# Two-layer encoder with four mixing branches and gated feed-forward

A Trainium2 kernel in Tile, and a series of changes to it. Each change is traced through the code, then its result is given.

The kernel splits each streamed weight block and the activation it multiplies into float32r high and low parts and adds three matmuls per product into PSUM banks `A` and `B`. A Python model, `Clock`, estimates engine times. The main loop uses it to interleave the matmul `items` of two token tiles with generator `chains` that normalise, run attention, gate and merge. Flags, bank holds and the model's times fix the order in which the code issues instructions, and Tile turns the resulting reads and writes into semaphores. Weights stream through 4 `RAW` buffers into 10 `WHI`/`WLO` pairs, and a pair is reused after both token tiles have used it.

## The inputs

The reference program's inputs, by name, type and shape:

~~~text
x: float32 [1, 256, 1024]
mem: float32 [1, 256, 1024]
norm_mix_g: float32 [2, 1024]
norm_mem_g: float32 [2, 1024]
w_in: float32 [2, 1024, 2304]
w_gate: float32 [2, 1024, 4096]
ret_decay_fwd: float32 [2, 4]
ret_decay_bwd: float32 [2, 4]
ret_norm_g: float32 [2, 256]
pool_w: float32 [2, 4, 64, 64]
pool_scale: float32 [2, 256]
na_q_norm_g: float32 [2, 64]
na_k_norm_g: float32 [2, 64]
na_rpb: float32 [2, 4, 15, 31]
mem_q_norm_g: float32 [2, 64]
mem_k_norm_g: float32 [2, 64]
w_mem_kv: float32 [2, 1024, 512]
w_branch: float32 [2, 4, 256, 1024]
w_out: float32 [2, 1024, 1024]
norm_ffn_g: float32 [2, 1024]
w_ffn_in: float32 [2, 1024, 5632]
w_ffn_out: float32 [2, 2816, 1024]
~~~

## The kernel

This version passes the check below.

~~~python
from contextlib import ExitStack
import numpy as np
import concourse.bass as bass
import concourse.tile as tile
from concourse import mybir
from concourse._compat import with_exitstack
F32 = mybir.dt.float32
F32R = mybir.dt.float32r
AF = mybir.ActivationFunctionType
ALU = mybir.AluOpType
AX = mybir.AxisListType
P = 128
D = 1024
KD = D // P
S = 256
NT = S // P
DEPTH = 2
BW = 256
NH = 4
HD = 64
FF = 2816
NJ = FF // 256
EPS = 1e-6
NEG = -1e30
GRID_W = 64
WIN_R, WIN_C = 8, 16
NS = 10
NR = 4
LEAD = 7
MAX_LAG = 8
WARM = 6.6
WINDOW = (6, 4, 1.5, 0.4)
VERBOSE = False
BRANCHES = (2, 3, 0, 1)
class Engine:
    def __init__(self, real, clock, name):
        self.real, self.clock, self.name = real, clock, name
    def __getattr__(self, op):
        f = getattr(self.real, op)
        def call(*args, **kw):
            outs = [kw[k] for k in ("out", "accum_out") if kw.get(k) is not None]
            ins = [v for k, v in kw.items() if k not in ("out", "accum_out")]
            rest = list(args)
            if "out" not in kw:
                outs.append(rest.pop(0))
            self.clock.enter(self.name, op, outs, [v for v in ins + rest if isinstance(v, bass.AP)], kw)
            return f(*args, **kw)
        return call
class Clock:
    LATENCY = 0.12
    def __init__(self):
        self.at = dict.fromkeys(("PE", "ACT", "DVE", "POOL", "SP", "DMA"), 0.6)
        self.reads, self.writes = {}, {}
        self.mark = 0.0
        self.column = None
    @property
    def now(self):
        return self.at["PE"]
    def cost(self, eng, op, outs, ins, kw):
        n = max([x.free_size() for x in outs[-1:] + ins[:1]])
        if eng == "PE":
            o = outs[0]
            n = o.free_size() * (2 if self.now < WARM else 1)
            if op == "transpose":
                return n * 0.84e-3
            if ins[0].dtype == F32R:
                return n * 0.416e-3 + 0.003
            half = o.partition_size() == HD and o.base_partition()
            if o.partition_size() == HD:
                pair, self.column = self.column, None if half else n
                if half and pair == n:
                    return 0.02
            return max(n, 128) * 1.67e-3
        if eng == "ACT":
            return 0.1 + n * 0.83e-3 + 0.1 * (kw.get("accum_out") is not None) + 0.04 * isinstance(kw.get("scale"), bass.AP)
        if eng == "POOL":
            return 0.3 + 0.17 * n
        if op in ("tensor_copy", "tensor_scalar", "tensor_scalar_mul", "tensor_scalar_add", "memset"):
            return 0.07 + n * 0.55e-3
        return 0.07 + n * 1.05e-3 + 0.05 * (op == "scalar_tensor_tensor")
    def span(self, x):
        (stride, parts), *free = x.ap
        if x.space == bass.MemoryType.PSUM:
            return x.tensor.name, 0, P, 0, 1
        p, lo = divmod(x.offset, stride)
        return x.tensor.name, p, p + parts, lo, lo + sum((n - 1) * s for s, n in free) + 1
    def last(self, table, x, skip=None):
        key, p0, p1, lo, hi = self.span(x)
        return max([e for q0, q1, l, h, e, who in table.get(key, ())
                    if q0 < p1 and p0 < q1 and l < hi and lo < h and who != skip], default=-1.0)
    def note(self, table, x, end, eng):
        key, p0, p1, lo, hi = self.span(x)
        old = [r for r in table.get(key, ()) if r[4] > end - 60 and not (p0 <= r[0] and r[1] <= p1 and lo <= r[2] and r[3] <= hi)]
        table[key] = old + [(p0, p1, lo, hi, end, eng)]
    def enter(self, eng, op, outs, ins, kw):
        ins = [x for x in ins if x.space != bass.MemoryType.DRAM]
        outs = [x for x in outs if x.space != bass.MemoryType.DRAM]
        skip = "PE" if eng == "PE" else None
        t = max([self.last(self.writes, x) + self.LATENCY for x in ins]
                + [self.last(self.reads, x, eng) + self.LATENCY for x in ins if x.space == bass.MemoryType.PSUM]
                + [max(self.last(self.writes, x, skip), self.last(self.reads, x, skip)) + self.LATENCY for x in outs] + [self.at[eng]])
        if op == "dma_start":
            self.at[eng] = t + 0.48
            t = max(self.at["DMA"], t + 1.1) + (outs + ins)[0].nbytes() / 360e3
            self.at["DMA"] = t
            end = t + 0.9
        else:
            end = self.at[eng] = t + self.cost(eng, op, outs, ins, kw)
        for x in ins:
            self.note(self.reads, x, end, eng)
        for x in outs:
            self.note(self.writes, x, end, eng)
        self.mark = max(self.mark, end)
class Timed:
    def __init__(self, nc, clock):
        for attr, name in (("tensor", "PE"), ("scalar", "ACT"), ("vector", "DVE"), ("gpsimd", "POOL"), ("sync", "SP")):
            setattr(self, attr, Engine(getattr(nc, attr), clock, name))
@with_exitstack
def tile_encoder(ctx: ExitStack, tc: tile.TileContext, a: dict, out: bass.AP):
    clock = Clock()
    nc = Timed(tc.nc, clock)
    sb = ctx.enter_context(tc.tile_pool(name="sb", bufs=1))
    pp = ctx.enter_context(tc.tile_pool(name="pp", bufs=1, space=bass.MemoryType.PSUM))
    def st(shape, dt, name):
        return sb.tile(shape, dt, tag=name, name=name)
    def unit(name):
        return st([P, 512], F32, name)
    A = [pp.tile([P, 512], F32, tag=f"A{i}", name=f"A{i}") for i in range(4)]
    B = [pp.tile([P, 512], F32, tag=f"B{i}", name=f"B{i}") for i in range(2)]
    C = [pp.tile([P, 512], F32, tag=f"C{i}", name=f"C{i}") for i in range(2)]
    RAW = [st([P, 1024], F32, f"raw{i}") for i in range(NR)]
    WHI = [st([P, 1024], F32R, f"whi{i}") for i in range(NS)]
    WLO = [st([P, 1024], F32R, f"wlo{i}") for i in range(NS)]
    HHI = [st([P, KD, P], F32R, f"hhi{t}") for t in range(NT)]
    HLO = [st([P, KD, P], F32R, f"hlo{t}") for t in range(NT)]
    BHI = [st([P, 2, S], F32R, f"bhi{i}") for i in range(4)]
    BLO = [st([P, 2, S], F32R, f"blo{i}") for i in range(4)]
    X = [st([P, D], F32, f"x{t}") for t in range(NT)]
    XN = [st([P, D], F32, f"xn{t}") for t in range(NT)]
    GT = st([P, D], F32, "gt")
    GT2 = st([P, D], F32, "gt2")
    QK = [unit(f"qk{i}") for i in range(5)]
    LS = st([P, 2, 2, S], F32R, "ls")
    RS = st([P, 2, 2, S], F32R, "rs")
    RL = st([P, 2, S], F32R, "rl")
    SC = [unit(f"sc{i}") for i in range(2)]
    PT = [unit(f"pt{i}") for i in range(2)]
    MEM = [st([P, D], F32, f"mem{t}") for t in range(NT)]
    DD = [MEM[i // 2][:, (i % 2) * 512:(i % 2 + 1) * 512] for i in range(4)]
    BI2 = XN
    BI = [XN[i // 2][:, (i % 2) * 512:(i % 2 + 1) * 512] for i in range(4)]
    W = [unit(f"w{i}") for i in range(6)]
    ident_gain = st([P, P + 3 * DEPTH * KD], F32, "ident_gain")
    ident = ident_gain[:, :P]
    GAIN = [[ident_gain[:, P + (3 * l + i) * KD:P + (3 * l + i + 1) * KD] for i in range(3)] for l in range(DEPTH)]
    rope = st([P, NT, 2, HD], F32, "rope")
    rgb = st([P, BW], F32, "rgb")
    lg = st([P, 16], F32, "lg")
    cols = st([P, 6 + 2 * HD], F32, "cols")
    colg = cols[:, 0:6]
    poolw = cols[:, 6:].rearrange("p (r c) -> p r c", r=2)
    rms = st([P, 3 * NT], F32, "rms")
    RH, RF, RM = ([rms[:, NT * i + t:NT * i + t + 1] for t in range(NT)] for i in range(3))
    mhalf = st([P, 8], F32, "mhalf")
    NSM = 12
    small = [st([P, 8], F32, f"sm{i}") for i in range(NSM)]
    sm_next = [0]
    def sm():
        sm_next[0] += 1
        return small[sm_next[0] % NSM]
    slots = []
    def rows(w, k0, n, c0, c1):
        return w[k0 * P:(k0 + n) * P, c0:c1].rearrange("(k p) c -> p k c", p=P)
    def add_block(w, c0):
        for q in range(4):
            slots.append((rows(w, 2 * q, 2, c0, c0 + 512), (2, 512)))
    for l in range(DEPTH):
        add_block(a["w_in"][l], 1280)
        add_block(a["w_in"][l], 1792)
        add_block(a["w_in"][l], 0)
        add_block(a["w_in"][l], 512)
        for q in range(2):
            slots.append((rows(a["w_in"][l], 4 * q, 4, 1024, 1280), (4, 256)))
        for n in BRANCHES:
            for blk in range(2):
                add_block(a["w_gate"][l], n * D + blk * 512)
                if n == BRANCHES[0] and blk == 0:
                    add_block(a["w_mem_kv"][l], 0)
            for blk in range(2):
                slots.append((rows(a["w_branch"][l, n], 0, 2, blk * 512, blk * 512 + 512), (2, 512)))
        for blk in range(2):
            add_block(a["w_out"][l], blk * 512)
        def ffn_in(j):
            w = a["w_ffn_in"][l].rearrange("k (g c) -> k g c", g=2)
            for q in range(4):
                src = w[2 * q * P:(2 * q + 2) * P, :, j * 256:(j + 1) * 256]
                slots.append((src.rearrange("(k p) g c -> p k g c", p=P), (2, 2, 256)))
        def ffn_out(j):
            for blk in range(2):
                slots.append((rows(a["w_ffn_out"][l], 2 * j, 2, blk * 512, blk * 512 + 512), (2, 512)))
        for j in range(NJ):
            ffn_in(j)
            if j >= 3:
                ffn_out(j - 3)
        for j in range(NJ - 3, NJ):
            ffn_out(j)
    n_slots = len(slots)
    HALVES = [slice(c * 512, (c + 1) * 512) for c in range(2)]
    state = {"dma": 0, "hi": 0, "lo": 0, "free": 0, "urgent": 0}
    done_slots = set()
    def shaped(t, dims):
        if len(dims) == 2:
            return t.rearrange("p (a b) -> p a b", b=dims[1])
        return t.rearrange("p (a b c) -> p a b c", b=dims[1], c=dims[2])
    def issue_dmas(n=NR):
        while state["dma"] < min(n_slots, state["lo"] + n):
            j = state["dma"]
            src, dims = slots[j]
            dst = shaped(RAW[j % NR], dims)
            if len(dims) == 2:
                nc.sync.dma_start(out=dst, in_=src)
            else:
                for k in range(dims[0]):
                    nc.sync.dma_start(out=dst[:, k], in_=src[:, k])
            state["dma"] += 1
    def split_hi():
        j = state["hi"]
        nc.scalar.copy(WHI[j % NS], RAW[j % NR])
        state["hi"] += 1
    def split_lo():
        j = state["lo"]
        for o in HALVES if j < 3 else [slice(None)]:
            nc.vector.tensor_sub(WLO[j % NS][:, o], RAW[j % NR][:, o], WHI[j % NS][:, o].bitcast(F32))
        state["lo"] += 1
        issue_dmas()
    def soon(t, slack=0.4):
        return t <= clock.now + slack
    def pump():
        window = WINDOW[max(0, min(state["lo"] - items[min(pos[0], len(items) - 1)]["j"], len(WINDOW) - 1))]
        if state["urgent"]:
            window = min(window, 0.8)
        for _ in range(2):
            j = state["lo"]
            if j < state["hi"] and soon(clock.at["DVE"], window) and soon(clock.last(clock.writes, WHI[j % NS])):
                split_lo()
            j = state["hi"]
            if (j < min(n_slots, state["free"] + NS, state["lo"] + NR) and soon(clock.at["ACT"], window)
                    and soon(clock.last(clock.writes, RAW[j % NR]))
                    and soon(max(clock.last(clock.reads, w[j % NS]) for w in (WHI, WLO)))):
                split_hi()
    def use_up_to(j):
        assert j < state["free"] + NS, (j, state)
        while state["lo"] <= j:
            if state["hi"] <= j:
                split_hi()
            split_lo()
    def release(j):
        done_slots.add(j)
        while state["free"] in done_slots:
            state["free"] += 1
    chains = []
    held = {}
    def hold(*tiles):
        for u in tiles:
            held[id(u)] = held.get(id(u), 0) + 1
    def done(*tiles):
        for u in tiles:
            held[id(u)] -= 1
    def acquire(*tiles):
        while any(held.get(id(u)) or not soon(clock.last(clock.reads, u), 0.1) for u in tiles):
            yield
        hold(*tiles)
    def start(gen, *reads):
        hold(*reads)
        chains.append([clock.now, gen])
    def until(step):
        return step[0] if isinstance(step, tuple) else clock.mark + (step or 0)
    def background():
        again = True
        while again:
            again = False
            for c in list(chains):
                if soon(c[0], 0.1):
                    clock.mark = clock.now
                    try:
                        c[0] = max(until(next(c[1])), clock.now + 0.15)
                    except StopIteration:
                        chains.remove(c)
                    again = True
    flags = {}
    def raise_flag(name):
        flags[name] = clock.mark
    def when(*names):
        return max([flags.get(n, float("inf")) for n in names], default=0.0)
    def need(*names):
        while not soon(when(*names), 0.1):
            yield
    def there(*aps):
        while not soon(max(clock.last(clock.writes, x) for x in aps), 0.1):
            yield (0,)
    def act_h(t, k):
        return HHI[t][:, k, :], HLO[t][:, k, :]
    def act_b(i):
        def f(t, k):
            return BHI[i][:, k, t * P:(t + 1) * P], BLO[i][:, k, t * P:(t + 1) * P]
        return f
    def act_mem(t, k):
        return BHI[k // 2][:, k % 2, t * P:(t + 1) * P], BLO[k // 2][:, k % 2, t * P:(t + 1) * P]
    def scale_rows(out, in_, col):
        if clock.at["ACT"] < clock.at["DVE"]:
            nc.scalar.activation(out, in_, AF.Copy, scale=col)
        else:
            nc.vector.tensor_scalar_mul(out, in_, col)
    def hi_lo(hi, lo, ps, bank, flag):
        nc.scalar.copy(hi, ps)
        raise_flag(flag + "hi")
        def rest():
            yield from need(flag + "hi")
            nc.vector.tensor_sub(lo, ps, hi.bitcast(F32))
            done(bank)
            raise_flag(flag)
        start(rest())
    def flat(u):
        return u.rearrange("p k s -> p (k s)")
    def half_norm(src, t, c, act, gain, flag, bank, pre=None):
        urgent = act is act_h
        state["urgent"] += urgent
        yield from there(src[:, HALVES[c]])
        if pre is not None:
            pre(c)
            yield from there(src[:, HALVES[c]])
        yield from acquire(bank)
        for k in range(4 * c, 4 * c + 4):
            nc.tensor.transpose(bank[:, (k % 4) * P:(k % 4 + 1) * P], src[:, k * P:(k + 1) * P], ident)
        yield from there(bank)
        ks = [(bank[:, (k % 4) * P:(k % 4 + 1) * P], gain[:, k:k + 1], *act(t, k)) for k in range(4 * c, 4 * c + 4)]
        for ps, g, hi, lo in ks:
            nc.scalar.activation(hi, ps, AF.Copy, scale=g)
        for k, (ps, g, hi, lo) in enumerate(ks):
            if k % 2 == 0:
                yield from there(hi.bitcast(F32))
                if k == 2:
                    raise_flag(f"{flag}c{c}")
            nc.vector.scalar_tensor_tensor(out=lo, in0=ps, scalar=g, in1=hi.bitcast(F32), op0=ALU.mult, op1=ALU.subtract)
        done(bank)
        state["urgent"] -= urgent
    def rms_chain(src, rs, junk, flag, after=()):
        yield from need(*after)
        ss = sm()
        for h, o in enumerate(HALVES):
            yield from there(src[:, o])
            nc.scalar.activation(junk, src[:, o], AF.Square, accum_out=ss[:, h:h + 1])
        yield
        nc.vector.tensor_scalar(ss[:, 2:3], ss[:, 0:1], ss[:, 1:2], 1.0 / D, op0=ALU.add, op1=ALU.mult)
        nc.vector.tensor_scalar_add(ss[:, 3:4], ss[:, 2:3], EPS)
        nc.gpsimd.tensor_tensor(out=rs, in0=ss[:, 3:4], in1=mhalf[:, 0:1], op=ALU.pow)
        raise_flag("r" + flag)
    def norm(t, flag, gain, rs, pre):
        for c in range(2):
            start(half_norm(X[t], t, c, act_h, gain, flag, C[c], pre), A[2 * t + c])
        start(rms_chain(X[t], rs, SC[t], flag, halves(flag)))
    def halves(*names):
        return [f"{n}c{c}" for n in names for c in range(2)]
    def head_norm(ps, dst, g, scale=None):
        ss = sm()
        rs = sm()
        yield
        if scale is None:
            nc.scalar.activation(dst, ps, AF.Square)
        else:
            nc.scalar.activation(dst, ps, AF.Square, scale=scale)
        yield
        nc.vector.tensor_reduce(out=ss[:, :g], in_=dst.rearrange("p (g d) -> p g d", d=HD), axis=AX.X, op=ALU.add)
        nc.vector.tensor_scalar(ss[:, :g], ss[:, :g], 1.0 / HD, EPS, op0=ALU.mult, op1=ALU.add)
        nc.gpsimd.tensor_tensor(out=rs[:, :g], in0=ss[:, :g], in1=mhalf[:, :g], op=ALU.pow)
        yield
        if scale is not None:
            nc.vector.tensor_scalar_mul(rs[:, :g], rs[:, :g], scale)
        nc.vector.tensor_tensor(
            out=dst.rearrange("p (g d) -> p g d", d=HD), in0=ps.rearrange("p (g d) -> p g d", d=HD),
            in1=rs[:, :g].unsqueeze(2).to_broadcast([P, g, HD]), op=ALU.mult)
    def half(u):
        return u.rearrange("p (t c) -> p t c", t=NT)
    nv, mv, rv, gs, pv = QK
    dist = unit("dist")
    def ev_nqk(l, ps, t):
        yield from need(f"rh{t}@{l}")
        yield from head_norm(ps, W[t], 8, RH[t])
        done(ps)
        raise_flag(f"nqk{t}@{l}")
    def ev_nvmq(l, ps, t):
        yield from need(f"rh{t}@{l}")
        nc.scalar.activation(half(nv)[:, t, :], ps[:, :BW], AF.Copy, scale=RH[t])
        yield from head_norm(ps[:, BW:], half(W[2])[:, t, :], 4, RH[t])
        done(ps)
        raise_flag(f"nvmq{t}@{l}")
    def ev_mem(l, ps, t):
        yield from need(f"rmemT{t}@{l}")
        nc.scalar.activation(half(mv)[:, t, :], ps[:, BW:], AF.Copy, scale=RM[t])
        yield from head_norm(ps[:, :BW], half(W[3])[:, t, :], 4, RM[t])
        done(ps)
        raise_flag(f"mem{t}@{l}")
    def ev_rqk(l, ps, t):
        yield from need(f"na_qk@{l}")
        o = W[t].rearrange("p (g h d) -> p g h d", h=2, d=32)
        i = ps.rearrange("p (g h d) -> p g h d", h=2, d=32)
        b = W[4 + t].rearrange("p (g h d) -> p g h d", h=2, d=32)
        cos = rope[:, t, 0, :].unsqueeze(1).to_broadcast([P, 8, HD])
        nc.vector.scalar_tensor_tensor(out=W[t].rearrange("p (g d) -> p g d", d=HD), in0=ps.rearrange("p (g d) -> p g d", d=HD), scalar=RH[t],
                                       in1=cos, op0=ALU.mult, op1=ALU.mult)
        yield
        for h in range(2):
            sin = rope[:, t, 1, h * 32:(h + 1) * 32].unsqueeze(1).to_broadcast([P, 8, 32])
            nc.vector.scalar_tensor_tensor(out=b[:, :, h, :], in0=i[:, :, 1 - h, :], scalar=RH[t], in1=sin, op0=ALU.mult, op1=ALU.mult)
        done(ps)
        yield
        nc.vector.tensor_add(W[t], W[t], W[4 + t])
        raise_flag(f"rqk{t}@{l}")
    def ev_rvg(l, ps, t):
        nc.scalar.activation(half(rv)[:, t, :], ps[:, :BW], AF.Copy, scale=RH[t])
        nc.scalar.activation(half(gs)[:, t, :], ps[:, BW:], AF.Copy, scale=RH[t])
        done(ps)
        raise_flag(f"rvg{t}@{l}")
        return
        yield
    def ev_pv(l, ps, t):
        nc.scalar.activation(half(pv)[:, t, :], ps[:, :BW], AF.Copy, scale=RH[t])
        done(ps)
        raise_flag(f"pv{t}@{l}")
        return
        yield
    def to_heads(left, right, gains):
        yield from acquire(C[0], C[1])
        for src, bank in ((left, C[0]), (right, C[1])):
            for r in range(2):
                for t in range(NT):
                    nc.tensor.transpose(half(bank)[:, r, t * P:(t + 1) * P], src[t][:, r * P:(r + 1) * P], ident)
        yield
        own = [slice(i * HD, (i + 1) * HD) for i in range(2)]
        def hi(dst, bank, gain, i):
            if gain is None:
                nc.scalar.copy(dst, half(bank)[own[i]])
            else:
                nc.scalar.activation(dst, half(bank)[own[i]], AF.Copy, scale=gain[own[i]])
        def lo(dst, bank, gain, i, h):
            if gain is None:
                nc.vector.tensor_sub(dst, half(bank)[own[i]], h.bitcast(F32))
            else:
                nc.vector.scalar_tensor_tensor(out=dst, in0=half(bank)[own[i]], scalar=gain[own[i]], in1=h.bitcast(F32),
                                               op0=ALU.mult, op1=ALU.subtract)
        for i in range(2):
            hi(LS[own[i], i], C[0], gains[0], i)
        yield
        for i in range(2):
            lo(LS[own[1 - i], i], C[0], gains[0], i, LS[own[i], i])
        done(C[0])
        for i in range(2):
            for j in range(2):
                hi(RS[own[j], i], C[1], gains[1], i)
        yield
        for i in range(2):
            lo(RL[own[i]], C[1], gains[1], i, RS[own[i], i])
        done(C[1])
        yield
    def scores(out, h, tok):
        r, i = h // 2, h % 2
        own = slice(i * HD, (i + 1) * HD)
        nc.tensor.matmul(out, LS[:, i, r, tok], RS[:, i, r, :], start=True, stop=False)
        nc.tensor.matmul(out, LS[own, i, r, tok], RL[own, r, :], start=False, stop=True)
    def attention(l, v, branch, bias):
        yield from acquire(B[0], B[1], C[1])
        for r in range(2):
            for t in range(NT):
                for i in range(2):
                    scores(half(B[i])[:, t, :], 2 * r + i, slice(t * P, (t + 1) * P))
            yield
            for i in range(2):
                s, rc = SC[i], sums[i]
                src = B[i]
                if bias:
                    nc.vector.tensor_add(s, src, BI[2 * r + i])
                    src = s
                nc.vector.tensor_reduce(out=rc[:, 4:6], in_=half(src), axis=AX.X, op=ALU.max, negate=True)
                yield
            for i in range(2):
                s, rc = SC[i], sums[i]
                src = s if bias else B[i]
                for t in range(NT):
                    nc.scalar.activation(half(s)[:, t, :], half(src)[:, t, :], AF.Exp, bias=rc[:, 4 + t:5 + t], accum_out=rc[:, t:t + 1])
                yield
            for i in range(2):
                s, rc = SC[i], sums[i]
                nc.vector.reciprocal(out=rc[:, 2:4], in_=rc[:, 0:2])
                for t in range(NT):
                    scale_rows(half(s)[:, t, :], half(s)[:, t, :], rc[:, 2 + t:3 + t])
                yield
            yield
            for i in range(2):
                for m in range(2):
                    for t in range(NT):
                        nc.tensor.transpose(half(B[i])[:, m, t * P:(t + 1) * P], half(SC[i])[:, t, m * P:(m + 1) * P], ident)
                nc.scalar.copy(PT[i], B[i])
                yield
            yield
            for m in range(2):
                for i in range(2):
                    h = 2 * r + i
                    nc.tensor.matmul(half(C[1])[i * HD:(i + 1) * HD, r, :], half(v)[:, m, h * HD:(h + 1) * HD], half(PT[i])[:, m, :],
                                     start=(m == 0), stop=(m == 1), skip_group_check=True)
            yield
        raise_flag(f"av{branch}@{l}")
        yield from need(f"memkv@{l}")
        hi_lo(flat(BHI[branch]), flat(BLO[branch]), C[1], C[1], f"br{branch}@{l}")
        done(B[0], B[1])
        yield
    sums = [st([P, 8], F32, f"sums{i}") for i in range(2)]
    def branch_chain(l):
        yield from need(f"nqk0@{l}", f"nqk1@{l}", f"params@{l}")
        yield from to_heads([W[0], W[1]], [W[0][:, BW:], W[1][:, BW:]], [colg[:, c:c + 1] for c in (0, 1)])
        raise_flag(f"na_qk@{l}")
        yield from need(f"nvmq0@{l}", f"nvmq1@{l}")
        yield from attention(l, nv, 2, True)
        yield from need(f"mem0@{l}", f"mem1@{l}", f"decay@{l}")
        yield from to_heads(*([half(W[2 + i])[:, t, :] for t in range(NT)] for i in range(2)), [colg[:, c:c + 1] for c in (2, 3)])
        yield
        yield from attention(l, mv, 3, False)
        yield from need(f"rqk0@{l}", f"rqk1@{l}")
        yield from to_heads([W[0][:, BW:], W[1][:, BW:]], [W[0], W[1]], [None, None])
        yield from need(f"rvg0@{l}", f"rvg1@{l}")
        yield from acquire(B[0], B[1], C[1])
        yield
        for r in range(6):
            if r < 4:
                ps = B[r % 2]
                for m in range(2):
                    scores(half(ps)[:, m, :], r, slice(m * P, (m + 1) * P))
                nc.vector.scalar_tensor_tensor(out=DD[r], in0=ps, scalar=HD ** -0.5, in1=DD[r], op0=ALU.mult, op1=ALU.mult)
            yield
            if r == 1:
                nc.scalar.activation(W[5], gs, AF.Sigmoid)
            if r == 2:
                yield from need(f"rgb@{l}")
                nc.vector.tensor_mul(gs, gs, W[5])
                nc.vector.tensor_tensor(out=half(gs), in0=half(gs), in1=rgb.unsqueeze(1).to_broadcast([P, NT, BW]), op=ALU.mult)
            if 2 <= r:
                h = r - 2
                if h % 2:
                    for m in range(2):
                        for i in range(2):
                            nc.tensor.matmul(half(C[1])[i * HD:(i + 1) * HD, h // 2, :], half(rv)[:, m, (h - 1 + i) * HD:(h + i) * HD],
                                             half(DD[h - 1 + i])[:, m, :], start=(m == 0), stop=(m == 1), skip_group_check=True)
                    nc.scalar.copy(half(W[4])[:, h // 2, :], half(C[1])[:, h // 2, :])
            yield
        for t in range(NT):
            for r in range(2):
                nc.tensor.transpose(half(C[1])[:, t, r * P:(r + 1) * P], half(W[4])[:, r, t * P:(t + 1) * P], ident)
        yield from head_norm(C[1], W[4], 8)
        done(C[1])
        nc.vector.tensor_mul(W[4], W[4], gs)
        yield
        yield from acquire(C[0])
        v = half(C[0])
        for r in range(2):
            for t in range(NT):
                nc.tensor.transpose(v[:, r, t * P:(t + 1) * P], half(W[4])[:, t, r * P:(r + 1) * P], ident)
        hi_lo(flat(BHI[0]), flat(BLO[0]), C[0], C[0], f"br0@{l}")
        yield from need(f"pv0@{l}", f"pv1@{l}")
        for r in range(2):
            nc.sync.dma_start(out=MEM[r], in_=a["pool_a"][r])
        yield
        reach = 8
        for r in range(2):
            for m, q0, q1, first in ((0, 0, P + reach, True), (1, P - reach, P + reach, False), (1, P + reach, S, True)):
                for i in range(2):
                    g, b = 2 * r + i, i * HD
                    nc.tensor.matmul(half(B[0])[b:b + HD, r, q0:q1], half(pv)[:, m, g * HD:(g + 1) * HD], half(DD[g])[:, m, q0:q1],
                                     start=first, stop=q1 != P + reach or m == 1, skip_group_check=True)
        nc.scalar.copy(W[4], B[0])
        yield
        for g in range(4):
            b = (g % 2) * HD
            nc.tensor.matmul(half(B[1])[b:b + HD, g // 2, :], poolw[b:b + HD, g // 2, :], half(W[4])[b:b + HD, g // 2, :], start=True, stop=True,
                             skip_group_check=True)
        for r in range(2):
            nc.scalar.activation(BHI[1][:, r, :], half(B[1])[:, r, :], AF.Copy, scale=colg[:, 4 + r:5 + r])
            nc.vector.scalar_tensor_tensor(out=BLO[1][:, r, :], in0=half(B[1])[:, r, :], scalar=colg[:, 4 + r:5 + r],
                                           in1=BHI[1][:, r, :].bitcast(F32), op0=ALU.mult, op1=ALU.subtract)
        done(B[0], B[1])
        raise_flag(f"br1@{l}")
    def decay_chain(l):
        yield from need(f"memT@{l}", f"dist@{l}", "lg")
        for h in range(NH):
            f, b = lg[:, l * 4 + h:l * 4 + h + 1], lg[:, 8 + l * 4 + h:9 + l * 4 + h]
            scale_rows(DD[h], dist, f)
            yield
            nc.vector.scalar_tensor_tensor(out=DD[h], in0=dist, scalar=b, in1=DD[h], op0=ALU.mult, op1=ALU.min)
            yield
            nc.scalar.activation(DD[h], DD[h], AF.Exp)
            yield
        raise_flag(f"decay@{l}")
    def load_mem(l):
        for t in range(NT):
            nc.sync.dma_start(out=MEM[t], in_=a["mem"][0, t * P:(t + 1) * P, :])
            yield 0.01
        raise_flag(f"mem@{l}")
    def prefetch_chain(l):
        nc.sync.dma_start(out=cols, in_=a["cols"][l])
        if l == 0:
            nc.sync.dma_start(out=rope, in_=a["rope"])
        yield from need(*halves(f"h0@{l}"))
        nc.sync.dma_start(out=BI2[0], in_=a["bias"][l, 0])
        if l == 0:
            yield from load_mem(0)
        yield from need(*halves(f"h1@{l}"))
        yield from there(cols)
        for c in (0, 2):
            nc.vector.tensor_scalar_mul(colg[:, c:c + 1], colg[:, c:c + 1], HD ** -0.5)
        raise_flag(f"params@{l}")
        nc.sync.dma_start(out=BI2[1], in_=a["bias"][l, 1])
        nc.sync.dma_start(out=dist, in_=a["dist"])
        raise_flag(f"dist@{l}")
        if l == 0:
            nc.sync.dma_start(out=lg, in_=a["decay"].partition_broadcast(P))
            yield 8
            start(log_sigmoid())
        yield 40
        nc.sync.dma_start(out=rgb, in_=a["ret_norm_g"][l].partition_broadcast(P))
        raise_flag(f"rgb@{l}")
    def mem_chain(l):
        yield from need(f"mem@{l}", *halves(f"h1@{l}"))
        for t in range(NT):
            start(rms_chain(MEM[t], RM[t], mv, f"memT{t}@{l}"))
            for c in range(2):
                start(half_norm(MEM[t], t, c, act_mem, GAIN[l][1], f"memT{t}@{l}", C[0]))
            yield
        yield from need(*halves(f"memT0@{l}", f"memT1@{l}"))
        raise_flag(f"memT@{l}")
    def log_sigmoid():
        t0, t1, t2 = (st([P, 16], F32, f"ls{i}") for i in range(3))
        nc.vector.tensor_scalar_mul(t0, lg, -1.0)
        nc.vector.tensor_max(t0, t0, lg)
        yield
        nc.scalar.activation(t0, t0, AF.Exp, scale=-1.0)
        yield
        nc.vector.tensor_scalar_add(t1, t0, 2.0)
        nc.vector.reciprocal(out=t1, in_=t1)
        yield
        nc.vector.tensor_mul(t0, t0, t1)
        nc.vector.tensor_mul(t1, t0, t0)
        yield
        nc.vector.tensor_scalar_mul(t2, t1, 1.0 / 17)
        for c in (15, 13, 11, 9, 7, 5, 3):
            nc.vector.scalar_tensor_tensor(out=t2, in0=t2, scalar=1.0 / c, in1=t1, op0=ALU.add, op1=ALU.mult)
            yield
        nc.vector.scalar_tensor_tensor(out=t2, in0=t2, scalar=1.0, in1=t0, op0=ALU.add, op1=ALU.mult)
        nc.vector.tensor_scalar_min(lg, lg, 0.0)
        yield
        nc.vector.scalar_tensor_tensor(out=lg, in0=t2, scalar=-2.0, in1=lg, op0=ALU.mult, op1=ALU.add)
        nc.vector.tensor_scalar_mul(lg[:, 8:16], lg[:, 8:16], -1.0)
        raise_flag("lg")
    items = []
    base = [0]
    def add(n_js, act, bank, nk, n=512, first=True, last=True, req=None, end=None, lag=1):
        per = nk // n_js
        for q in range(n_js):
            items.append({"j": base[0], "k0": q * per, "per": per, "act": act, "bank": bank, "n": n, "lag": lag(q) if callable(lag) else lag,
                          "first": first and q == 0, "last": last and q == n_js - 1,
                          "req": (lambda t, q=q: req(t, q)) if req else None, "end": end if q == n_js - 1 else None})
            base[0] += 1
    def on(i):
        return lambda t: A[2 * t + i]
    def residual(t):
        def f(blk):
            o = X[t][:, blk * 512:(blk + 1) * 512]
            nc.vector.tensor_add(o, o, A[2 * t + blk])
            done(A[2 * t + blk])
        return f
    def gate_chain(ps, g, t):
        yield
        nc.scalar.activation(g, ps, AF.Sigmoid, scale=RH[t])
        done(ps)
    GATE = [[half(g)[:, t, :] for t in range(NT)] for g in (GT, GT2)]
    MERGED = [[half(XN[t])[:, blk, :] for blk in range(2)] for t in range(NT)]
    def merge_chain(l, n, ps, t, blk):
        g = GATE[blk][t]
        m = MERGED[t][blk]
        yield
        if n == 0:
            nc.vector.tensor_mul(m, ps, g)
            done(ps)
        else:
            nc.vector.tensor_mul(g, ps, g)
            done(ps)
            yield
            nc.vector.tensor_add(m, m, g)
        if n == 3:
            raise_flag(f"merged{t}{blk}@{l}")
    def merged_T(l, t):
        yield from need(f"merged{t}0@{l}", f"merged{t}1@{l}")
        if t == 1 and l + 1 < DEPTH:
            start(load_mem(l + 1))
        for blk in range(2):
            yield from acquire(C[blk])
            for k in range(4):
                nc.tensor.transpose(C[blk][:, k * P:(k + 1) * P], MERGED[t][blk][:, k * P:(k + 1) * P], ident)
            ks = slice(4 * blk, 4 * blk + 4)
            hi_lo(HHI[t][:, ks, :], HLO[t][:, ks, :], C[blk].rearrange("p (k s) -> p k s", s=P), C[blk], f"mgT{t}{blk}@{l}")
    HID = [[half(W[2 * (j % 2) + t]) for t in range(NT)] for j in range(2)]
    def hid_chain(l, j, t, ps):
        yield from need(f"rhf{t}@{l}")
        s, h = HID[j % 2][t][:, 0, :], HID[j % 2][t][:, 1, :]
        nc.scalar.activation(s, ps[:, :256], AF.Sigmoid, scale=RF[t])
        yield
        nc.vector.scalar_tensor_tensor(out=s, in0=ps[:, :256], scalar=RF[t], in1=s, op0=ALU.mult, op1=ALU.mult)
        nc.vector.scalar_tensor_tensor(out=h, in0=ps[:, 256:], scalar=RF[t], in1=s, op0=ALU.mult, op1=ALU.mult)
        done(ps)
        raise_flag(f"hid{j}{t}@{l}")
    def hid_T(l, j):
        yield from need(f"hid{j}0@{l}", f"hid{j}1@{l}")
        yield
        c = C[j % 2]
        yield from acquire(c)
        for r in range(2):
            for t in range(NT):
                nc.tensor.transpose(half(c)[:, r, t * P:(t + 1) * P], HID[j % 2][t][:, 1, r * P:(r + 1) * P], ident)
        hi_lo(flat(BHI[j % 4]), flat(BLO[j % 4]), c, c, f"hT{j}@{l}")
    def store(t, blk):
        for c in range(blk * 512, blk * 512 + 512, 256):
            o = X[t][:, c:c + 256]
            nc.vector.tensor_add(o, o, A[2 * t + blk][:, c % 512:c % 512 + 256])
            nc.sync.dma_start(out=out[0, t * P:(t + 1) * P, c:c + 256], in_=o)
    def layer(l):
        def then(ev, bank):
            return lambda t: start(ev(l, bank(t), t), bank(t))
        def first(t):
            start(ev_nqk(l, A[2 * t], t), A[2 * t])
            if t == 0:
                start(branch_chain(l))
                start(mem_chain(l))
                start(decay_chain(l))
                if l:
                    start(prefetch_chain(l))
        def after_kv(t):
            if t == 1:
                raise_flag(f"memkv@{l}")
            start(ev_mem(l, A[2 * t], t), A[2 * t])
        lead = LEAD if l else 3
        add(4, act_h, on(0), KD, end=first, lag=lead, req=lambda t, q: (f"h{t}@{l}c{q // 2}",))
        add(4, act_h, on(1), KD, end=then(ev_nvmq, on(1)), lag=lead)
        add(4, act_h, on(0), KD, end=then(ev_rqk, on(0)))
        add(4, act_h, on(1), KD, end=then(ev_rvg, on(1)))
        add(2, act_h, on(0), KD, n=256, end=then(ev_pv, on(0)))
        for n, br in enumerate(BRANCHES):
            for blk in range(2):
                def gate_end(t, blk=blk, bank=on(1 if n == 0 else blk)):
                    start(gate_chain(bank(t), GATE[blk][t], t), bank(t))
                add(4, act_h, on(1 if n == 0 else blk), KD, lag=5 if n == 3 and blk == 1 else 1, end=gate_end)
                if n == 0 and blk == 0:
                    add(4, act_mem, on(0), KD, end=after_kv, req=lambda t, q: (f"memT@{l}",))
            for blk in range(2):
                def up_end(t, n=n, blk=blk):
                    start(merge_chain(l, n, A[2 * t + blk], t, blk), A[2 * t + blk])
                    if n == 3 and blk == 1:
                        start(merged_T(l, t))
                add(1, act_b(br), on(blk), 2, lag=5 if n == 3 else 1, end=up_end, req=lambda t, q, br=br: (f"br{br}@{l}",))
        def out_end(t):
            norm(t, f"hf{t}@{l}", GAIN[l][2], RF[t], residual(t))
        add(4, act_h, on(0), KD, lag=lambda q: q + 1, req=lambda t, q: (f"mgT{t}{q // 2}@{l}",))
        add(4, act_h, on(1), KD, lag=lambda q: min(q + 5, LEAD), end=out_end)
        def ffn_in(j):
            bank = on(j - 1) if j in (1, 2) else (lambda t: B[t])
            def end(t):
                start(hid_chain(l, j, t, bank(t)), bank(t))
                if t == 1:
                    start(hid_T(l, j))
            add(4, act_h, bank, KD, lag=LEAD if j < 2 else 1, end=end, req=lambda t, q: (f"hf{t}@{l}c{q // 2}",))
        def ffn_out(j):
            for blk in range(2):
                last = j == NJ - 1
                def end(t, blk=blk):
                    if l + 1 == DEPTH:
                        store(t, blk)
                    elif blk == 1:
                        norm(t, f"h{t}@{l + 1}", GAIN[l + 1][0], RH[t], residual(t))
                add(1, act_b(j % 4), on(blk), 2, first=j == 0, last=last, lag=1 if j < NJ - 4 else 2 * (j - NJ + 4) + blk + 1,
                    end=end if last else None, req=lambda t, q: (f"hT{j}@{l}",))
        for j in range(NJ):
            ffn_in(j)
            if j >= 3:
                ffn_out(j - 3)
        for j in range(NJ - 3, NJ):
            ffn_out(j)
    pos = [0, 0]
    def ready(t):
        if pos[t] == len(items) or t == 1 and pos[1] == pos[0]:
            return float("inf")
        it = items[pos[t]]
        j = it["j"]
        at = when(*it["req"](t)) if it["req"] else 0.0
        at = max(at, clock.last(clock.writes, WLO[j % NS][:, 0:512]) if j < state["lo"] else clock.now + 0.5)
        if it["first"]:
            if held.get(id(it["bank"](t))):
                return float("inf")
            at = max(at, clock.last(clock.reads, it["bank"](t)))
        return at
    def emit(t):
        it = items[pos[t]]
        j, per, n = it["j"], it["per"], it["n"]
        use_up_to(j)
        ps = it["bank"](t)[:, :n]
        for kk in range(per):
            hi, lo = it["act"](t, it["k0"] + kk)
            whi = WHI[j % NS].rearrange("p (a b) -> p a b", b=n)[:, kk, :]
            wlo = WLO[j % NS].rearrange("p (a b) -> p a b", b=n)[:, kk, :]
            nc.tensor.matmul(ps, hi, whi, start=it["first"] and kk == 0, stop=False)
            nc.tensor.matmul(ps, hi, wlo, start=False, stop=False)
            nc.tensor.matmul(ps, lo, whi, start=False, stop=it["last"] and kk == per - 1)
            if kk < per - 1:
                background()
                pump()
        if t == 1:
            release(j)
        pos[t] += 1
        if it["end"]:
            clock.mark = clock.now
            it["end"](t)
    def warm(*aps):
        while clock.now < max(clock.last(clock.writes, x) for x in aps):
            nc.tensor.matmul(B[0][:, 0:P], W[0][:, 0:P], W[0][:, P:2 * P], start=True, stop=True)
            clock.at["PE"] += 0.21 if clock.now < 6.2 else 0
    def first_rms(t):
        while state["hi"] < 3 + t:
            yield
        yield from rms_chain(X[t], RH[t], SC[t], f"h{t}@0", halves("h0@0", "h1@0"))
    with tc.manual_schedule():
        nc.vector.memset(W[0][:, 0:P], 0.0)
        nc.vector.memset(mhalf, -0.5)
        def load_x(t, c):
            nc.sync.dma_start(out=X[t][:, HALVES[c]], in_=a["x"][0, t * P:(t + 1) * P, HALVES[c]])
        nc.scalar.activation(small[0], mhalf, AF.Square)
        clock.at["ACT"] += 1.2
        load_x(0, 0)
        nc.sync.dma_start(out=ident_gain, in_=a["ident_gain"])
        issue_dmas(1)
        load_x(1, 0)
        issue_dmas(2)
        load_x(0, 1)
        load_x(1, 1)
        issue_dmas()
        for c in range(2):
            for t in range(NT):
                start(half_norm(X[t], t, c, act_h, GAIN[0][0], f"h{t}@0", (C[0], B[1], C[1], A[3])[2 * t + c]))
        for t in range(NT):
            start(first_rms(t))
        start(prefetch_chain(0))
        for l in range(DEPTH):
            layer(l)
        assert base[0] == n_slots
        while pos[1] < len(items) or chains:
            background()
            pump()
            lag = pos[0] - pos[1]
            r0, r1 = ready(0), ready(1)
            if lag >= MAX_LAG:
                r0 = float("inf")
            want = items[pos[0]]["lag"] if pos[0] < len(items) else 0
            if soon(r0) and lag < want:
                emit(0)
            elif soon(r1):
                emit(1)
            elif soon(r0):
                emit(0)
            else:
                if pos[0] == 0:
                    nc.tensor.matmul(B[0][:, 0:P], W[0][:, 0:P], W[0][:, 0:P], start=True, stop=True)
                    continue
                later = [r0, r1] + [c[0] for c in chains]
                clock.at["PE"] = max(clock.now + 0.05, min(later))
                assert clock.now < 5000
        assert state["lo"] == n_slots
        if VERBOSE:
            print("clock", clock.at)
def _constants():
    f = np.float32
    p = np.arange(P)
    half_d = HD // 2
    inv = f(10000.0) ** (-np.arange(half_d, dtype=f) / f(half_d))
    ang = np.arange(S, dtype=f)[:, None] * inv[None, :].astype(f)
    cos, sin = np.cos(ang).astype(f), np.sin(ang).astype(f)
    rope = np.stack([np.concatenate([cos, cos], 1), np.concatenate([-sin, sin], 1)], 1)
    rope = np.ascontiguousarray(rope.reshape(NT, P, 2, HD).transpose(1, 0, 2, 3))
    m = np.arange(S)
    d = (m[None, :] - m[:, None]).astype(f)
    dist = np.ascontiguousarray(d.reshape(NT, P, S).transpose(1, 0, 2).reshape(P, NT * S))
    pool = np.zeros((4, S, S), f)
    for g, w in enumerate((2, 4, 8, 16)):
        lo, hi = np.clip(m - w // 2, 0, S), np.clip(m + w // 2, 0, S)
        inside = (m[:, None] >= lo[None, :]) & (m[:, None] < hi[None, :])
        pool[g] = inside / (hi - lo)[None, :].astype(np.float64) - np.eye(S)
    pool = np.ascontiguousarray(pool.reshape(2, 2, 2, P, S).transpose(0, 3, 1, 2, 4).reshape(2, P, 4 * S))
    return {"rope": rope, "dist": dist, "pool_a": pool}
def _bias_index():
    rows = S // GRID_W
    q = np.arange(S)
    r, c = q // GRID_W, q % GRID_W
    c_lo = np.clip(c - WIN_C // 2, 0, GRID_W - WIN_C)
    wr = min(WIN_R, rows)
    r_lo = np.clip(r - wr // 2, 0, rows - wr)
    ok = (c[None, :] >= c_lo[:, None]) & (c[None, :] < c_lo[:, None] + WIN_C)
    ok &= (r[None, :] >= r_lo[:, None]) & (r[None, :] < r_lo[:, None] + wr)
    at = (r[None, :] - r[:, None] + WIN_R - 1) * (2 * WIN_C - 1) + c[None, :] - c[:, None] + WIN_C - 1
    return np.where(ok, at, (2 * WIN_R - 1) * (2 * WIN_C - 1))
_INS = [
    "x", "mem", "w_in", "w_gate", "ret_norm_g", "w_mem_kv", "w_branch", "w_out", "w_ffn_in", "w_ffn_out",
]
def kernel(**inputs):
    import concourse.bacc as _bacc
    from concourse.bass_utils import run_bass_kernel_spmd as _run
    given = {n: np.ascontiguousarray(inputs[n]) for n in _INS}
    rpb = np.asarray(inputs["na_rpb"]).reshape(DEPTH, NH, -1)
    rpb = np.concatenate([rpb, np.full((DEPTH, NH, 1), NEG, np.float32)], -1)
    bias = rpb[:, :, _bias_index()].reshape(DEPTH, 2, 2, NT, P, S)
    given["bias"] = np.ascontiguousarray(bias.transpose(0, 1, 4, 2, 3, 5).reshape(DEPTH, 2, P, 4 * S))
    scale = np.asarray(inputs["pool_scale"]).reshape(DEPTH, 2, P).transpose(0, 2, 1)
    gains = [np.asarray(inputs[n]) for n in ("na_q_norm_g", "na_k_norm_g", "mem_q_norm_g", "mem_k_norm_g")]
    gains = np.stack([np.concatenate([g, g], 1) for g in gains], 2)
    pw = np.asarray(inputs["pool_w"]).reshape(DEPTH, 2, 2, HD, HD)
    pw = pw.transpose(0, 2, 3, 1, 4).reshape(DEPTH, P, 2 * HD)
    given["cols"] = np.ascontiguousarray(np.concatenate([gains, scale, pw], 2))
    gain = np.stack([np.asarray(inputs[n]) for n in ("norm_mix_g", "norm_mem_g", "norm_ffn_g")], 1)
    given["ident_gain"] = np.concatenate([np.eye(P, dtype=np.float32), gain.reshape(-1, P).T], 1)
    given["decay"] = np.concatenate([np.asarray(inputs[n]).reshape(-1) for n in ("ret_decay_fwd", "ret_decay_bwd")])
    given |= _constants()
    nc = _bacc.Bacc("TRN2", target_bir_lowering=False, num_devices=1)
    aps = {}
    arrays = {}
    for n, v in given.items():
        arrays[f"in_{n}"] = v
        aps[n] = nc.dram_tensor(f"in_{n}", v.shape, mybir.dt.from_np(v.dtype), kind="ExternalInput").ap()
    out = nc.dram_tensor("out", (1, S, D), F32, kind="ExternalOutput").ap()
    with tile.TileContext(nc) as tc:
        tile_encoder(tc, aps, out)
    r = _run(nc, [arrays], core_ids=[0])
    return r.results[0]["out"]
~~~

## The check

Each version is built for the chip and then run in the instruction-level simulator with its race detector on. The run must end, and the outputs must be finite and agree with the reference within bounds. A version can fail by a data race (a PSUM bank conflict among them), a semaphore race, a deadlock, NaN or inf, wrong values, a read of memory that it has not written, or a refusal by the build. The simulator fills memory that was never written with NaN and refuses most reads of bytes that still belong to an earlier tile. Tile gives a tile its slot at its first write; tiles of one tag take their slots in the order in which the code first writes them, while other ready work may be reordered; a deadlock over slots is found when the kernel is built.

## Change 1, to the kernel above

~~~diff
--- before.py
+++ after.py
@@ -725,10 +725,10 @@
                 nc.tensor.transpose(half(c)[:, r, t * P:(t + 1) * P], HID[j % 2][t][:, 1, r * P:(r + 1) * P], ident)
         hi_lo(flat(BHI[j % 4]), flat(BLO[j % 4]), c, c, f"hT{j}@{l}")
     def store(t, blk):
-        for c in range(blk * 512, blk * 512 + 512, 256):
+        for i, c in enumerate(range(blk * 512, blk * 512 + 512, 256)):
             o = X[t][:, c:c + 256]
             nc.vector.tensor_add(o, o, A[2 * t + blk][:, c % 512:c % 512 + 256])
-            nc.sync.dma_start(out=out[0, t * P:(t + 1) * P, c:c + 256], in_=o)
+            (nc.scalar if i else nc.sync).dma_start(out=out[0, t * P:(t + 1) * P, c:c + 256], in_=o)
     def layer(l):
         def then(ev, bank):
             return lambda t: start(ev(l, bank(t), t), bank(t))
@@ -824,12 +824,55 @@
         if it["end"]:
             clock.mark = clock.now
             it["end"](t)
-    def warm(*aps):
-        while clock.now < max(clock.last(clock.writes, x) for x in aps):
-            nc.tensor.matmul(B[0][:, 0:P], W[0][:, 0:P], W[0][:, P:2 * P], start=True, stop=True)
-            clock.at["PE"] += 0.21 if clock.now < 6.2 else 0
+    def warm(n):
+        for _ in range(n):
+            nc.tensor.matmul(B[0][:, 0:P], W[0][:, 0:P], W[0][:, 0:P], start=True, stop=True)
+    def begin():
+        parts = {(0, 0): (C[0], (0, 1)), (0, 1): (B[1], (2, 3)), (1, 0): (C[1], (0, 1)), (1, 1): (A[3], (2, 3)),
+                 (0, 2): (C[0], (4, 5, 6, 7)), (1, 2): (C[1], (4, 5, 6, 7))}
+        def turn(t, *which):
+            for c in which:
+                bank, ks = parts[t, c]
+                for i, k in enumerate(ks):
+                    nc.tensor.transpose(bank[:, i * P:(i + 1) * P], X[t][:, k * P:(k + 1) * P], ident)
+        def split(t, c):
+            bank, ks = parts[t, c]
+            ks = [(bank[:, i * P:(i + 1) * P], GAIN[0][0][:, k:k + 1], *act_h(t, k)) for i, k in enumerate(ks)]
+            for ps, g, hi, lo in ks:
+                nc.scalar.activation(hi, ps, AF.Copy, scale=g)
+            for ps, g, hi, lo in ks:
+                nc.vector.scalar_tensor_tensor(out=lo, in0=ps, scalar=g, in1=hi.bitcast(F32), op0=ALU.mult, op1=ALU.subtract)
+            if c:
+                raise_flag(f"h{t}@0c{c - 1}")
+        def weights():
+            split_hi()
+            split_lo()
+        state["by_hand"] = True
+        warm(6)
+        turn(0, 0, 1)
+        warm(2)
+        split(0, 0)
+        weights()
+        emit(0)
+        turn(1, 0, 1)
+        split(0, 1)
+        split(1, 0)
+        emit(1)
+        weights()
+        split(1, 1)
+        turn(0, 2)
+        emit(0)
+        turn(1, 2)
+        split(0, 2)
+        weights()
+        emit(1)
+        split(1, 2)
+        weights()
+        emit(0)
+        emit(1)
+        state["by_hand"] = False
     def first_rms(t):
-        while state["hi"] < 3 + t:
+        while state["hi"] < 5 + t:
             yield
         yield from rms_chain(X[t], RH[t], SC[t], f"h{t}@0", halves("h0@0", "h1@0"))
     with tc.manual_schedule():
~~~

The change issues every second output store from `nc.scalar`, rewrites `warm`, defines a hand-ordered `begin`, and makes `first_rms` wait for two more high splits. Two things are to be checked: whether `state["hi"]` reaches `5 + t` without needing anything that waits on `first_rms`, and whether each store on `nc.scalar` is ordered after the `tensor_add` that fills its `X[t]` slice.

`first_rms(t)` now idles until `state["hi"]` reaches 5 or 6. `split_hi` raises that counter; `pump` calls it as `RAW` data lands, below `state["free"] + NS` and `state["lo"] + NR`, and `ready` lets item `j` go only when `j < state["lo"]`. Items 0 to 3 write `A[2 * t]` and wait for `h{t}@0c{q // 2}`, which `half_norm` raises; items 4 to 7 write `A[2 * t + 1]`. The first item held up by the statistics is item 8, which reuses `A[2 * t]`, held by `ev_nqk` during `need(f"rh{t}@{l}")`. Item 5 therefore finds the counter at 6 or more, before any item depends on `first_rms`.

In `store`, `c` is 0 and 256, or 512 and 768, and `i` = 1 sends the second of each pair through ACT. The `tensor_add` writes `o` and the DMA reads the same `o`, so Tile makes the DMA wait for DVE's add. The Trainium skill's DMA page puts such a wait on the issuing sequencer and lets ACT issue plain copies. The eight stores cover disjoint parts of `out`. `begin` and `warm(n)` are definitions only; the start-up block still starts `half_norm`, `first_rms` and `prefetch_chain`.

Verdict: it passes the check.

Result: the version passed the check.

## Change 2, to the kernel above

This one passes the check and is taken as given; later changes start from it.

~~~diff
--- before.py
+++ after.py
@@ -142,7 +142,7 @@
     QK = [unit(f"qk{i}") for i in range(5)]
     LS = st([P, 2, 2, S], F32R, "ls")
     RS = st([P, 2, 2, S], F32R, "rs")
-    RL = st([P, 2, S], F32R, "rl")
+    RL = st([P, 2, 2, S], F32R, "rl")
     SC = [unit(f"sc{i}") for i in range(2)]
     PT = [unit(f"pt{i}") for i in range(2)]
     MEM = [st([P, D], F32, f"mem{t}") for t in range(NT)]
@@ -459,14 +459,13 @@
                 hi(RS[own[j], i], C[1], gains[1], i)
         yield
         for i in range(2):
-            lo(RL[own[i]], C[1], gains[1], i, RS[own[i], i])
+            lo(RL[own[i], i], C[1], gains[1], i, RS[own[i], i])
         done(C[1])
         yield
     def scores(out, h, tok):
         r, i = h // 2, h % 2
-        own = slice(i * HD, (i + 1) * HD)
         nc.tensor.matmul(out, LS[:, i, r, tok], RS[:, i, r, :], start=True, stop=False)
-        nc.tensor.matmul(out, LS[own, i, r, tok], RL[own, r, :], start=False, stop=True)
+        nc.tensor.matmul(out, LS[:, i, r, tok], RL[:, i, r, :], start=False, stop=True)
     def attention(l, v, branch, bias):
         yield from acquire(B[0], B[1], C[1])
         for r in range(2):
@@ -636,7 +635,7 @@
         yield from need(*halves(f"memT0@{l}", f"memT1@{l}"))
         raise_flag(f"memT@{l}")
     def log_sigmoid():
-        t0, t1, t2 = (st([P, 16], F32, f"ls{i}") for i in range(3))
+        t0, t1, t2 = (rgb[:, 16 * i:16 * i + 16] for i in range(3))
         nc.vector.tensor_scalar_mul(t0, lg, -1.0)
         nc.vector.tensor_max(t0, t0, lg)
         yield
@@ -835,6 +834,8 @@
     with tc.manual_schedule():
         nc.vector.memset(W[0][:, 0:P], 0.0)
         nc.vector.memset(mhalf, -0.5)
+        for i in range(2):
+            nc.gpsimd.memset(RL[(1 - i) * HD:(2 - i) * HD, i].bitcast(F32), 0.0)
         def load_x(t, c):
             nc.sync.dma_start(out=X[t][:, HALVES[c]], in_=a["x"][0, t * P:(t + 1) * P, HALVES[c]])
         nc.scalar.activation(small[0], mhalf, AF.Square)
~~~

## Change 3, on top of change 2

~~~diff
--- before.py
+++ after.py
@@ -459,7 +459,7 @@
                 hi(RS[own[j], i], C[1], gains[1], i)
         yield
         for i in range(2):
-            lo(RL[own[i], i], C[1], gains[1], i, RS[own[i], i])
+            lo(RL[own[i]], C[1], gains[1], i, RS[own[i], i])
         done(C[1])
         yield
     def scores(out, h, tok):
~~~

The change makes `to_heads` pass `RL[own[i]]` instead of `RL[own[i], i]` to `lo`, with `RL` still shaped `[P, 2, 2, S]`. Two things are to be checked: whether that destination matches the shapes of `half(bank)[own[i]]` and `RS[own[i], i]` inside `lo`, and whether `RL[:, i, r, :]` in `scores` holds the low part on its own half and zeros on the other.

`lo` combines `dst` with `half(bank)[own[i]]` and `h`. `half(C[1])` is 128 by 2 by 256, so its 64-partition slice has 512 elements per partition, and `RS[own[i], i]` has 2 × 256 = 512 too. `RL` is `[P, 2, 2, S]`, and `RL[own[i]]` fixes no index behind the partitions, which leaves 2 × 2 × 256 = 1,024. The first `to_heads` passes gains from `colg`, so `lo` builds a `scalar_tensor_tensor`, which produces one output element per input element. The `LS[own[1 - i], i]` calls before it have 512 and pass; the `RL` call for `i` = 0 asks for 1,024 from 512.

The memsets zero `RL[64:128, 0]` and `RL[0:64, 1]`. `RL[own[0]]` spans partitions 0 to 63 of both indices and so includes `RL[0:64, 1]`; `RL[own[1]]` includes the other zeroed half. A write of that extent would erase the zeros, and `scores`, contracting all 128 partitions, would add a product of two low parts. That second fault concerns values, while element counts are compared as `to_heads` is traced, so the build stops first.

Verdict: the build refuses it.

Result: the version was refused by the build.

~~~text
AssertionError: scalar_tensor_tensor free size mismatch: AP[0] has 1024 elements per partition, AP[1] has 512 elements per partition
  line 518, in branch_chain: yield from to_heads([W[0], W[1]], [W[0][:, BW:], W[1][:, BW:]], [colg[:, c:c + 1] for c in (0, 1)])
  line 462, in to_heads: lo(RL[own[i]], C[1], gains[1], i, RS[own[i], i])
  line 449, in lo: nc.vector.scalar_tensor_tensor(out=dst, in0=half(bank)[own[i]], scalar=gain[own[i]], in1=h.bitcast(F32),
  line 47, in call: return f(*args, **kw)
~~~

## Change 4, on top of change 2

~~~diff
--- before.py
+++ after.py
@@ -834,8 +834,6 @@
     with tc.manual_schedule():
         nc.vector.memset(W[0][:, 0:P], 0.0)
         nc.vector.memset(mhalf, -0.5)
-        for i in range(2):
-            nc.gpsimd.memset(RL[(1 - i) * HD:(2 - i) * HD, i].bitcast(F32), 0.0)
         def load_x(t, c):
             nc.sync.dma_start(out=X[t][:, HALVES[c]], in_=a["x"][0, t * P:(t + 1) * P, HALVES[c]])
         nc.scalar.activation(small[0], mhalf, AF.Square)
~~~

The change removes the two `nc.gpsimd.memset` calls on `RL`, leaving the write in `to_heads` and the full-height matmul in `scores`. Two things are to be checked: whether every element of `RL[:, i, r, :]` is written before `scores` reads it, and whether the partitions outside `own[i]` add exactly zero to the product of `LS[:, i, r, tok]` and `RL[:, i, r, :]`.

The remaining store into `RL` is `lo(RL[own[i], i], C[1], gains[1], i, RS[own[i], i])`. For `i` = 0 it fills partitions 0 to 63 of `RL[:, 0]`, and for `i` = 1 partitions 64 to 127 of `RL[:, 1]`, each with 2 × 256 elements. `scores` takes `RL[:, i, r, :]`, all 128 partitions. Its first call from `attention` has `h` = 0, so `i` and `r` are 0, and the matmul streams `RL[:, 0, 0, :]`. Partitions 64 to 127 of that operand, 64 × 256 elements, have had no write, because the memset that filled them is gone. The read is refused at this second matmul of the first score block.

The other operand does not mask those partitions. `lo(LS[own[1 - i], i], C[0], gains[0], i, LS[own[i], i])` puts the low parts of the left operand in `LS[64:128, 0]`, and these are not zero. Each sum over 128 partitions would then include low part times leftover bytes. On a chip this is a real error too: the scores would take in whatever SBUF held there.

Verdict: it reads memory that it has not written, or goes out of bounds.

Result: the version read memory that it had not written, or went out of bounds.

~~~text
RuntimeError: Attempt to read data for sbuf tensor rl_118 (id: 55) accessed memory that's partially uninitialized
~~~
